# A change to a kernel

A Trainium2 kernel in Tile for eight cores. Each change is traced through the code before it is run; then its result is given, and at the end why.

## The inputs

From the reference program:

~~~python
D_MODEL = 1024
BATCH = 1
SEQ = 1024
DEPTH = 1
D_MIX = D_MODEL
HEAD_DIM = 64
N_ATT_HEADS = 8
D_ATT = N_ATT_HEADS * HEAD_DIM
N_GM_GROUPS = 8
GM_GROUP_DIM = 64
D_GM = N_GM_GROUPS * GM_GROUP_DIM
BLOCK = 128
CHUNK = 128
D_IN = 3 * D_ATT + N_ATT_HEADS + 2 * D_GM
D_FF = ((8 * D_MODEL // 3 + 255) // 256) * 256
PLE_DIM = 256
EPS = 1e-6
NEG_INF = -1e30
kernel_name = "hybrid_fox_gmlp_sandwich_ple"
_drawn_inputs = setup_float32
def setup_float32(seed: int = 0) -> dict:
    key = jax.random.key(0)
    ks = jax.random.split(key, 20)
    L = DEPTH
    f32 = jnp.float32
    def nrm(k, shape, scale):
        return jax.random.normal(k, shape, f32) * scale
    def gain(k, shape):
        return 1.0 + 0.05 * jax.random.normal(k, shape, f32)
    return {
        "x": jax.random.normal(ks[0], (BATCH, SEQ, D_MODEL), f32),
        "p": jax.random.normal(ks[1], (DEPTH, BATCH, SEQ, PLE_DIM), f32),
        "mix_pre_norm": gain(ks[2], (L, D_MODEL)),
        "mix_post_norm": gain(ks[3], (L, D_MODEL)),
        "w_in": nrm(ks[4], (L, D_MODEL, D_IN), D_MODEL ** -0.5),
        "b_forget": jax.random.uniform(ks[5], (L, N_ATT_HEADS), f32, 2.0, 6.0),
        "gm_v_norm": gain(ks[6], (L, D_GM)),
        "gm_w_s": nrm(ks[7], (L, N_GM_GROUPS, CHUNK, CHUNK), 0.5 * CHUNK ** -0.5),
        "gm_b_s": 1.0 + 0.05 * jax.random.normal(ks[8], (L, N_GM_GROUPS, CHUNK), f32),
        "mix_out_norm": gain(ks[9], (L, D_MIX)),
        "w_out": nrm(ks[10], (L, D_MIX, D_MODEL), D_MIX ** -0.5),
        "ffn_pre_norm": gain(ks[11], (L, D_MODEL)),
        "ffn_post_norm": gain(ks[12], (L, D_MODEL)),
        "w_ffn_in": nrm(ks[13], (L, D_MODEL, 2 * D_FF), D_MODEL ** -0.5),
        "w_ffn_out": nrm(ks[14], (L, D_FF, D_MODEL), D_FF ** -0.5),
        "w_ple": nrm(ks[15], (L, PLE_DIM, D_MODEL), PLE_DIM ** -0.5),
        "ple_norm": gain(ks[16], (L, D_MODEL)),
        "w_ple_gate": nrm(ks[17], (L, D_MODEL, D_MODEL), D_MODEL ** -0.5),
    }
def setup_float32(seed=0):
    import zlib
    import numpy as np
    out = dict(_drawn_inputs(seed))
    spreads = {}
    factors = {'gm_v_norm': 19.009, 'ple_norm': 3.853, 'gm_b_s': 5.955, 'ffn_post_norm': 2.842}
    for name, (base, spread) in spreads.items():
        noise = np.random.default_rng([zlib.crc32(name.encode()), seed]).standard_normal(out[name].shape)
        drawn = base * np.exp(spread * noise) if base else spread * noise
        out[name] = __import__('jax').numpy.asarray(drawn.astype(out[name].dtype))
    for name, factor in factors.items():
        out[name] = (out[name] * factor).astype(out[name].dtype)
    return out
def setup_inputs():
    return {k: jnp.asarray(v).astype(jnp.bfloat16) for k, v in setup_float32(0).items()}
~~~

## The kernel

This version passes the check below.

~~~python
from contextlib import ExitStack
from concourse import bass, mybir
from concourse.libnrt import PhysicalAddress, get_dma_mask_from_physical, logical_to_physical_core_id
BF = mybir.dt.bfloat16
F32 = mybir.dt.float32
I32 = mybir.dt.int32
AF = mybir.ActivationFunctionType
ALU = mybir.AluOpType
AX = mybir.AxisListType
EPS = 1e-6
ALL8 = ("core_a", "core_b", "hbm")
POOL = mybir.EngineType.Pool
RSQRT = AF.Abs_reciprocal_sqrt
NCH = 4
CW = 1024 // NCH
def input_shard_spec():
    return {
        "p": (None, None, ALL8, None),
        "b_forget": (None, ALL8),
        "gm_w_s": (None, ALL8, None, None),
        "gm_b_s": (None, ALL8, None),
        "gm_v_norm": (None, ALL8),
        "w_ffn_out": (None, "hbm", None),
    }
def _phys(arm, r):
    return logical_to_physical_core_id(arm.logical - arm.logical % 8 + r, arm.node_id_4 & 1, trn_type="TRN2")
def kernel(tc, ins, outs):
    nc = tc.nc
    V, S, G, T = nc.vector, nc.scalar, nc.gpsimd, nc.tensor
    x = ins["x"][0]
    out = outs[0][0]
    with ExitStack() as st:
        sb = st.enter_context(tc.sbuf_pool(name="sb", bufs=1))
        wk = st.enter_context(tc.sbuf_pool(name="wk", bufs=2))
        ps = st.enter_context(tc.psum_pool(name="ps", bufs=8))
        stA = ExitStack()
        pA = stA.enter_context(tc.sbuf_pool(name="pA", bufs=1))
        def bank(name, shape=(128, 512), dt=F32):
            return ps.tile(list(shape), dt, name=name, tag="ps")
        def ld(o, i, **kw):
            nc.sync.dma_start(out=o, in_=i, **kw)
        rcv = [sb.tile([128, 8, 64], BF, name=f"rcv{h}") for h in range(2)]
        hx = sb.tile([128, 2, 8, 128], BF, name="hx")
        prc = [sb.tile([128, 512], BF, name=f"prc{n}") for n in range(2)]
        fin = [sb.tile([128, 8, CW], BF, name=f"fin{j}") for j in range(NCH)]
        ident = sb.tile([128, 128], BF, name="ident")
        V.memset(ident[:], 0.0)
        G.affine_select(out=ident[:], in_=ident[:], compare_op=ALU.not_equal, fill=1.0, base=0, pattern=[[-1, 128]], channel_multiplier=1)
        eps_t = sb.tile([128, 1], F32, name="eps_t")
        V.memset(eps_t[:], EPS)
        xs = pA.tile([128, 8, 1024], BF, name="xs")
        winA = pA.tile([128, 8, 129], BF, name="winA")
        winB = pA.tile([128, 8, 192], BF, name="winB")
        w_in = ins["w_in"][0]
        for b in range(2):
            S.dma_start(out=xs[:, b, :], in_=x[b * 128:(b + 1) * 128, :])
        pid = nc.sync.partition_id()
        qkv = w_in[:, 0:1536].rearrange("(p k) (t c) -> p k t c", p=128, t=3)
        uv = w_in[:, 1544:2568].rearrange("(p k) (t c) -> p k t c", p=128, t=2)
        ff = w_in[:, 1536:1544].rearrange("(p k) t -> p k t", p=128)
        for t in range(2):
            ld(winA[:, :, t * 64:(t + 1) * 64], qkv[:, :, t, bass.ds(pid * 64, 64)])
        ld(winA[:, :, 128:129], ff[:, :, bass.ds(pid, 1)], allow_slow_non_contiguous=True)
        gpre = pA.tile([128, 8], BF, name="gpre")
        ld(gpre[:], ins["mix_pre_norm"][0].rearrange("(p k) -> p k", p=128))
        for b in range(2, 8):
            ld(xs[:, b, :], x[b * 128:(b + 1) * 128, :])
        for t in range(2):
            ld(winB[:, :, t * 64:(t + 1) * 64], uv[:, :, t, bass.ds(pid * 64, 64)])
        ld(winB[:, :, 128:192], qkv[:, :, 2, bass.ds(pid * 64, 64)])
        bfg = pA.tile([128, 1], BF, name="bfg")
        ld(bfg[:], ins["b_forget"][0].partition_broadcast(128))
        S.preload_act_table(RSQRT)
        gws = pA.tile([128, 128], BF, name="gws")
        ld(gws[:], ins["gm_w_s"][0, 0])
        gbs = pA.tile([128, 1], BF, name="gbs")
        ld(gbs[:], ins["gm_b_s"][0].rearrange("o p -> p o"), allow_slow_non_contiguous=True)
        gvn = pA.tile([128, 64], BF, name="gvn")
        ld(gvn[:], ins["gm_v_norm"][0].partition_broadcast(128))
        wo = sb.tile([128, 8, 1024], BF, name="wo")
        wos = ins["w_out"][0].rearrange("(k p) n -> p k n", p=128)
        for c in range(0, 8, 2):
            ld(wo[:, c:c + 2, :], wos[:, c:c + 2, :])
        gmix = sb.tile([128, 8], BF, name="gmix")
        ld(gmix[:], ins["mix_out_norm"][0].rearrange("(k p) -> p k", p=128), allow_slow_non_contiguous=True)
        gffn = sb.tile([128, 8], BF, name="gffn")
        ld(gffn[:], ins["ffn_pre_norm"][0].rearrange("(p k) -> p k", p=128))
        xo = sb.tile([128, 1024], BF, name="xo")
        ld(xo[:], x[bass.ds(pid * 128, 128), :])
        gpost = sb.tile([128, 1024], BF, name="gpost")
        ld(gpost[:], ins["mix_post_norm"][0].partition_broadcast(128))
        po = sb.tile([128, 256], BF, name="po")
        ld(po[:], ins["p"][0, 0])
        wple = sb.tile([128, 2, 1024], BF, name="wple")
        ld(wple[:], ins["w_ple"][0].rearrange("(k p) n -> p k n", p=128))
        gple = sb.tile([128, 1024], BF, name="gple")
        ld(gple[:], ins["ple_norm"][0].partition_broadcast(128))
        hp = pid % 2
        w1 = sb.tile([128, 8, 2, 1408], BF, name="w1")
        w1s = ins["w_ffn_in"][0].rearrange("(p k) (t c) -> p k t c", p=128, t=2)
        def ldw1(lo, hi):
            for t in range(2):
                ld(w1[:, :, t, lo:hi], w1s[:, :, t, bass.ds(hp * 1408 + lo, hi - lo)])
        ldw1(0, 256)
        ldw1(256, 512)
        ldw1(512, 768)
        ldw1(768, 1024)
        ldw1(1024, 1280)
        ldw1(1280, 1408)
        qT = pA.tile([128, 1024], BF, name="qT")
        kT = pA.tile([128, 1024], BF, name="kT")
        G.memset(qT[64:128, :], 0.0)
        G.memset(kT[64:128, :], 0.0)
        V.memset(qT[64:67, :], 1.0)
        V.memset(kT[96:97, :], 1.0)
        m1 = pA.tile([128, 128], BF, name="m1")
        G.memset(m1[:], 0.0)
        G.affine_select(out=m1[:], in_=m1[:], compare_op=ALU.is_ge, fill=-1e30, base=0, pattern=[[-1, 128]], channel_multiplier=1)
        m2 = pA.tile([128, 128], BF, name="m2")
        G.memset(m2[:], 0.0)
        G.affine_select(out=m2[:], in_=m2[:], compare_op=ALU.is_ge, fill=-1e30, base=0, pattern=[[1, 128]], channel_multiplier=-1)
        tri = pA.tile([128, 128], F32, name="tri")
        G.memset(tri[:], 1.0)
        G.affine_select(out=tri[:], in_=tri[:], compare_op=ALU.is_ge, fill=0.0, base=0, pattern=[[1, 128]], channel_multiplier=-1)
        onesf = pA.tile([128, 128], F32, name="onesf")
        G.memset(onesf[:], 1.0)
        ones8 = pA.tile([128, 8], F32, name="ones8")
        G.memset(ones8[:], 1.0)
        chl = pA.tile([128, 8, 67], BF, name="chl")
        G.memset(chl[:], 0.0)
        mng = pA.tile([128, 8, 97], BF, name="mng")
        G.memset(mng[:], 0.0)
        nat = pA.tile([128, 8, 194], BF, name="nat")
        G.memset(nat[:, :, 192:193], 1.0)
        for j in range(NCH):
            G.memset(fin[j][:], 0.0)
        cc = st.enter_context(tc.collective(replica_groups=[list(range(8))], shared_outs=[rcv[0][:], rcv[1][:], hx[:], prc[0][:], prc[1][:]] + [f[:] for f in fin], sems=5 + NCH))
        def to_pair(dst, src, sem):
            for arm in tc.SwitchCoreId([POOL], n=128):
                pa = PhysicalAddress.from_phys(_phys(arm, (arm.logical % 8) ^ 1))
                cc.remote_dma(dst, src, remote_sem=sem, pid=pa.pnc, routing_id=pa.rid, dma_engine_mask=0xFFFF)
        xT = pA.tile([128, 8, 1024], BF, name="xT")
        ssq = pA.tile([128, 8], F32, name="ssq")
        rs = pA.tile([128, 8], F32, name="rs")
        fl = pA.tile([128, 8], F32, name="fl")
        qkn = pA.tile([128, 8, 128], BF, name="qkn")
        def rb(ap, n, w):
            return ap.unsqueeze(2).broadcast_to([128, n, w])
        def blk(b):
            return slice(b * 128, (b + 1) * 128)
        def xpose(b):
            junk = wk.tile([128, 1024], BF, name="junk")
            S.activation(junk[:], xs[:, b, :], AF.Square, scale=1.0 / 32, accum_out=ssq[:, b:b + 1])
            if b % 2:
                S.activation(rs[:, b - 1:b + 1], ssq[:, b - 1:b + 1], RSQRT, bias=eps_t[:, 0:1])
            tp = bank("tp", (128, 8, 128), BF)
            xv = xs[:, b, :].rearrange("p (c k) -> p k c", k=8)
            for k in range(8):
                T.transpose(tp[:, k, :], xv[:, k, :], ident[:])
            V.tensor_copy(xT[:, :, blk(b)], tp[:])
        zb = {}
        def zAq(pr):
            p2 = slice(2 * pr, 2 * pr + 2)
            zv = zb[pr][:].rearrange("p (a c) -> p a c", a=2)
            V.tensor_tensor(qkn[:, p2, :], zv[:, :, 0:128], rb(rs[:, p2], 2, 128), op=ALU.mult)
        def zA(b, q=True):
            if b % 2 == 0:
                zb[b // 2] = bank("zt")
            zv = zb[b // 2][:].rearrange("p (a c) -> p a c", a=2)
            for k in range(8):
                T.matmul(zv[:, b % 2, 0:129], lhsT=xT[:, k, blk(b)], rhs=winA[:, k, :], start=(k == 0), stop=(k == 7))
            if b % 2 == 1:
                p2 = slice(b - 1, b + 1)
                V.tensor_tensor(fl[:, p2], zv[:, :, 128], rs[:, p2], op=ALU.mult)
                if q:
                    zAq(b // 2)
        def tqk(pr):
            tq = bank("tq", (128, 2, 128), BF)
            for i in range(2):
                T.transpose(tq[:, i, :], qkn[:, 2 * pr + i, :], ident[:])
            cs = slice(pr * 256, (pr + 1) * 256)
            V.tensor_scalar(qT[0:64, cs], tq[0:64, :, :].rearrange("p a c -> p (a c)"), 0.125, None, op0=ALU.mult)
            V.tensor_copy(kT[0:64, cs], tq[64:128, :, :].rearrange("p a c -> p (a c)"))
        zbB = {}
        x2 = pA.tile([128, 8, 128], BF, name="x2")
        t1 = pA.tile([128, 8, 128], BF, name="t1")
        def zB(b):
            if b % 2 == 0:
                zbB[b // 2] = bank("ztB")
            zv = zbB[b // 2][:, 0:384].rearrange("p (a c) -> p a c", a=2)
            for k in range(8):
                T.matmul(zv[:, b % 2, :], lhsT=xT[:, k, blk(b)], rhs=winB[:, k, :], start=(k == 0), stop=(k == 7))
        def zBe(b):
            zv = zbB[b // 2][:, 0:384].rearrange("p (a c) -> p a c", a=2)
            S.activation(nat[:, b, 0:192], zv[:, b % 2, :], AF.Copy, scale=rs[:, b:b + 1])
            S.activation(x2[:, b, :], zv[:, b % 2, 0:128], AF.Square, scale=rs[:, b:b + 1])
        def gt_(pr):
            p2 = slice(2 * pr, 2 * pr + 2)
            V.scalar_tensor_tensor(t1[:, p2, :], x2[:, p2, :], 1.0 / 0.044715, nat[:, p2, 0:128], op0=ALU.add, op1=ALU.mult)
        g2 = pA.tile([128, 8, 128], F32, name="g2")
        mu = pA.tile([128, 8], F32, name="mu")
        cen = pA.tile([128, 8, 64], F32, name="cen")
        sq = pA.tile([128, 8, 64], F32, name="sq")
        def gtanh(hf):
            hs_ = slice(4 * hf, 4 * hf + 4)
            S.activation(x2[:, hs_, :], t1[:, hs_, :], AF.Tanh, scale=0.7978845608 * 0.044715)
        def gmean(hf):
            hs_ = slice(4 * hf, 4 * hf + 4)
            G.tensor_tensor(t1[:, hs_, :], x2[:, hs_, :], nat[:, hs_, 0:128], op=ALU.mult)
            G.tensor_tensor(g2[:, hs_, :], t1[:, hs_, :], nat[:, hs_, 0:128], op=ALU.add)
        def gmu(hf):
            hs_ = slice(4 * hf, 4 * hf + 4)
            V.reduce_sum(mu[:, hs_], g2[:, hs_, 64:128], axis=AX.X)
            G.tensor_scalar(mu[:, hs_], mu[:, hs_], 1.0 / 64, None, op0=ALU.mult)
            G.tensor_tensor(cen[:, hs_, :], g2[:, hs_, 64:128], rb(mu[:, hs_], 4, 64), op=ALU.subtract)
            G.tensor_tensor(sq[:, hs_, :], cen[:, hs_, :], cen[:, hs_, :], op=ALU.mult)
            G.tensor_tensor(cen[:, hs_, :], cen[:, hs_, :], gvn[:].unsqueeze(1).broadcast_to([128, 4, 64]), op=ALU.mult)
        var = pA.tile([128, 8], F32, name="var")
        ry = pA.tile([128, 8], F32, name="ry")
        ra_ = pA.tile([128, 8], F32, name="ra_")
        vn = pA.tile([128, 8, 64], BF, name="vn")
        def newton_steps(y, a, xx, n=2):
            st_ = [lambda: V.tensor_scalar(y.bitcast(I32), xx.bitcast(I32), 1, None, op0=ALU.logical_shift_right),
                   lambda: V.tensor_scalar(y.bitcast(I32), y.bitcast(I32), -1, 0x5F3759DF, op0=ALU.mult, op1=ALU.add)]
            for it in range(n):
                st_ += [lambda: V.tensor_tensor(a, y, y, op=ALU.mult),
                        lambda: V.tensor_tensor(a, a, xx, op=ALU.mult),
                        lambda: V.tensor_scalar(a, a, -0.5, 1.5, op0=ALU.mult, op1=ALU.add),
                        lambda: V.tensor_tensor(y, y, a, op=ALU.mult)]
            return st_
        def newton(y, a, xx, n=2):
            for f in newton_steps(y, a, xx, n):
                f()
        def gvar(hf):
            hs_ = slice(4 * hf, 4 * hf + 4)
            return [lambda: V.reduce_sum(var[:, hs_], sq[:, hs_, :], axis=AX.X),
                    lambda: V.tensor_scalar(var[:, hs_], var[:, hs_], 1.0 / 64, 4 * EPS, op0=ALU.mult, op1=ALU.add)] + newton_steps(ry[:, hs_], ra_[:, hs_], var[:, hs_]) + [
                    lambda: G.tensor_tensor(vn[:, hs_, :], cen[:, hs_, :], rb(ry[:, hs_], 4, 64), op=ALU.mult)]
        wsrc = pA.tile([128, 512], BF, name="wsrc")
        V.memset(wsrc[:], 0.0)
        def warm(n):
            wb = bank("wb")
            for _ in range(n):
                T.matmul(wb[:], lhsT=wsrc[:, 0:128], rhs=wsrc[:], start=True, stop=True)
        man = st.enter_context(tc.manual_schedule(engines={mybir.EngineType.PE, mybir.EngineType.Activation, mybir.EngineType.DVE}))
        warm(6)
        xpose(0)
        xpose(1)
        warm(3)
        gpref = pA.tile([128, 8], F32, name="gpref")
        V.tensor_copy(gpref[:], gpre[:])
        for k in range(4):
            V.tensor_scalar(winA[:, k, :], winA[:, k, :], gpref[:, k:k + 1], None, op0=ALU.mult)
        for k in range(4, 8):
            S.activation(winA[:, k, :], winA[:, k, :], AF.Copy, scale=gpref[:, k:k + 1])
        bff = pA.tile([128, 1], F32, name="bff")
        V.tensor_copy(bff[:], bfg[:])
        xpose(2)
        zA(0)
        xpose(3)
        zA(1)
        xpose(4)
        zA(2)
        xpose(5)
        tqk(0)
        zA(3)
        xpose(6)
        zA(4)
        xpose(7)
        tqk(1)
        S.preload_act_table_set("natural_log_exp_and_others")
        for k in range(3):
            S.activation(winB[:, k, :], winB[:, k, :], AF.Copy, scale=gpref[:, k:k + 1])
        zA(5)
        zA(6)
        tqk(2)
        zA(7, False)
        V.tensor_scalar(fl[:], fl[:], bff[:, 0:1], None, op0=ALU.add)
        ab = pA.tile([128, 8], F32, name="ab")
        V.scalar_tensor_tensor(ab[:], fl[:], -1.0, fl[:], op0=ALU.mult, op1=ALU.min)
        zAq(3)
        tqk(3)
        for k in range(3, 6):
            V.tensor_scalar(winB[:, k, :], winB[:, k, :], gpref[:, k:k + 1], None, op0=ALU.mult)
        G.tensor_tensor(winB[:, 6:8, :], winB[:, 6:8, :], rb(gpre[:, 6:8], 2, 192), op=ALU.mult)
        gwm = pA.tile([128, 128], BF, name="gwm")
        G.affine_select(out=gwm[:], in_=gws[:], compare_op=ALU.is_ge, fill=0.0, base=0, pattern=[[-1, 128]], channel_multiplier=1)
        zB(0)
        ex = pA.tile([128, 8], F32, name="ex")
        S.activation(ex[:], ab[:], AF.Exp)
        l1 = pA.tile([128, 8], F32, name="l1")
        S.activation(l1[:], ex[:], AF.Ln, bias=1.0)
        S.preload_act_table_set("exp_and_others")
        zB(1)
        lf = pA.tile([128, 8], F32, name="lf")
        V.scalar_tensor_tensor(lf[:], fl[:], 0.0, l1[:], op0=ALU.min, op1=ALU.subtract)
        lx = pA.tile([128, 9], F32, name="lx")
        V.memset(lx[:, 0:1], 0.0)
        V.tensor_tensor_scan(lx[:, 1:9], ones8[:], lf[:], 0.0, op0=ALU.mult, op1=ALU.add)
        zBe(0)
        zBe(1)
        cps = bank("cps")
        T.matmul(cps[:, 0:8], lhsT=tri[:], rhs=lf[:], start=True, stop=False)
        T.matmul(cps[:, 0:8], lhsT=onesf[:], rhs=lx[:, 0:8], start=False, stop=True)
        V.tensor_scalar(chl[:, :, 64], cps[:, 0:8], -1.0, None, op0=ALU.mult)
        c1 = pA.tile([128, 8], F32, name="c1")
        V.scalar_tensor_tensor(c1[:], cps[:, 0:8], -1.0, chl[:, :, 64], op0=ALU.mult, op1=ALU.subtract)
        V.tensor_copy(chl[:, :, 65], c1[:])
        V.tensor_tensor(chl[:, :, 66], c1[:], chl[:, :, 65], op=ALU.subtract)
        zB(2)
        cr = [bank(f"cr{q}", (128, 512), BF) for q in range(2)]
        for j in range(8):
            T.transpose(cr[j // 4][0:67, blk(j % 4)], chl[:, j, :], ident[:])
        V.tensor_copy(kT[64:67, 0:512], cr[0][64:67, :])
        S.copy(kT[64:67, 512:1024], cr[1][64:67, :])
        snd = [sb.tile([128, 8, 64], BF, name=f"snd{h}") for h in range(2)]
        def a2a(h):
            inc = cc.remote_dma_broadcast_einops(rcv[h][:], snd[h][:], remote_sem=cc.sems[(0, 4 + NCH)[h]], rearrange="R p S c -> S p R c")
            cc.wait_inc(cc.sems[(0, 4 + NCH)[h]], inc, acquire=[rcv[h][:]])
        mx = pA.tile([128, 8, 2], F32, name="mx")
        def p1(i, c):
            h = i // 4
            n = min(512, (i + 1) * 128 - c * 512)
            s1 = bank("s1")
            diag = c == h
            T.matmul(s1[:, 0:n], lhsT=qT[0:96, blk(i)], rhs=kT[0:96, c * 512:c * 512 + n], start=True, stop=not diag)
            if diag:
                T.matmul(s1[:, n - 128:n], lhsT=ident[:], rhs=m1[:], start=False, stop=True)
            V.reduce_max(mx[:, i, c:c + 1], s1[:, 0:n], axis=AX.X)
        mrow = {}
        def mneg(h):
            mo_ = mng[:, 4 * h:4 * h + 4, 96]
            if h == 0:
                V.tensor_scalar(mo_, mx[:, 0:4, 0], -1.0, None, op0=ALU.mult)
            else:
                mm = pA.tile([128, 4], F32, name="mm")
                V.tensor_tensor(mm[:], mx[:, 4:8, 0], mx[:, 4:8, 1], op=ALU.max)
                V.tensor_scalar(mo_, mm[:], -1.0, None, op0=ALU.mult)
        def mtr(h):
            mr = bank("mr", (128, 512), BF)
            for i in range(4):
                T.transpose(mr[0:97, blk(i)], mng[:, h * 4 + i, :], ident[:])
            V.tensor_copy(qT[96:97, h * 512:(h + 1) * 512], mr[96:97, :])
        wT = [pA.tile([128, 4 * h + 4, 512], BF, name=f"wT{h}") for h in range(2)]
        def p2(h, j):
            lo = max(j * 128, h * 512)
            hi = h * 512 + 512
            s2 = bank("s2")
            diag = j >= 4 * h
            T.matmul(s2[:, 0:hi - lo], lhsT=kT[0:97, blk(j)], rhs=qT[0:97, lo:hi], start=True, stop=not diag)
            if diag:
                T.matmul(s2[:, 0:128], lhsT=ident[:], rhs=m2[:], start=False, stop=True)
            S.activation(wT[h][:, j, lo - h * 512:512], s2[:, 0:hi - lo], AF.Exp)
        avb = {}
        def pv(h, js):
            if h not in avb:
                avb[h] = bank("av")
            avv = avb[h][:, 0:260].rearrange("p (i c) -> p i c", i=4)
            for j in js:
                for i in range(max(0, j - 4 * h), 4):
                    T.matmul(avv[:, i, :], lhsT=wT[h][:, j, blk(i)], rhs=nat[:, j, 128:193], start=(j == 0 and i == 0), stop=(j == 4 * h + 3))
        def pvn(h):
            avv = avb[h][:, 0:260].rearrange("p (i c) -> p i c", i=4)
            rc = wk.tile([128, 4], F32, name="rc")
            V.reciprocal(rc[:], avv[:, :, 64])
            V.tensor_tensor(snd[0][:, 4 * h:4 * h + 4, :], avv[:, :, 0:64], rb(rc[:], 4, 64), op=ALU.mult)
        zB(3)
        p1(0, 0)
        p1(1, 0)
        p1(2, 0)
        p1(3, 0)
        zBe(2)
        zBe(3)
        gt_(0)
        mneg(0)
        p1(4, 0)
        zB(4)
        gt_(1)
        mtr(0)
        gtanh(0)
        gmean(0)
        p1(5, 0)
        p2(0, 0)
        p2(0, 1)
        zB(5)
        p1(6, 0)
        p2(0, 2)
        p2(0, 3)
        zBe(4)
        zBe(5)
        p1(7, 0)
        zB(6)
        gmu(0)
        p1(4, 1)
        zB(7)
        gt_(2)
        p1(5, 1)
        zBe(6)
        zBe(7)
        p1(6, 1)
        gt_(3)
        gtanh(1)
        p1(7, 1)
        mneg(1)
        gmean(1)
        v0 = gvar(0)
        v0.pop(0)()
        v0.pop(0)()
        pv(0, range(4))
        mtr(1)
        v0.pop(0)()
        p2(1, 0)
        p2(1, 1)
        pvn(0)
        for f in v0:
            f()
        gmu(1)
        for j in range(2, 8):
            p2(1, j)
            pv(1, [j - 2])
        pv(1, [6, 7])
        for f in gvar(1):
            f()
        pvn(1)
        a2a(0)
        gt = bank("gt", (128, 128), BF)
        T.transpose(gt[:], gwm[:], ident[:])
        gwT = pA.tile([128, 128], BF, name="gwT")
        V.tensor_scalar(gwT[:], gt[:], 0.5, None, op0=ALU.mult)
        gbf = pA.tile([128, 1], F32, name="gbf")
        V.tensor_scalar(gbf[:], gbs[:], 0.5, None, op0=ALU.mult)
        gmp = bank("gmp")
        T.matmul(gmp[:], lhsT=gwT[:], rhs=vn[:].rearrange("p a c -> p (a c)"), start=True, stop=True)
        V.scalar_tensor_tensor(snd[1][:], gmp[:].rearrange("p (a c) -> p a c", a=8), gbf[:, 0:1], g2[:, :, 0:64], op0=ALU.add, op1=ALU.mult)
        a2a(1)
        stA.close()
        pB = st.enter_context(tc.sbuf_pool(name="pB", bufs=1))
        w2 = pB.tile([128, 11, 1024], BF, name="w2")
        w2s = ins["w_ffn_out"][0].rearrange("(k p) n -> p k n", p=128)
        for (lo, hi) in ((0, 2), (2, 4), (4, 6), (6, 8), (8, 10), (10, 11)):
            ld(w2[:, lo:hi, :], w2s[:, lo:hi, :])
        gpost2 = sb.tile([128, 1024], BF, name="gpost2")
        ld(gpost2[:], ins["ffn_post_norm"][0].partition_broadcast(128))
        wg = pB.tile([128, 8, 1024], BF, name="wg")
        wgs = ins["w_ple_gate"][0].rearrange("(p k) n -> p k n", p=128)
        for k in range(0, 8, 2):
            ld(wg[:, k:k + 2, :], wgs[:, k:k + 2, :])
        def rs_of(name, q0, q1):
            bz = sb.tile([128, 1], F32, name=name + "b")
            V.tensor_scalar(bz[:], q0, EPS, None, op0=ALU.add)
            r = sb.tile([128, 1], F32, name=name)
            S.activation(r[:], q1, RSQRT, bias=bz[:, 0:1])
            return r
        gmixf = sb.tile([128, 8], F32, name="gmixf")
        G.tensor_copy(gmixf[:], gmix[:])
        gffnf = sb.tile([128, 8], F32, name="gffnf")
        G.tensor_copy(gffnf[:], gffn[:])
        S.preload_act_table(RSQRT)
        pT = sb.tile([128, 2, 128], BF, name="pT")
        tpp = bank("tpp", (128, 2, 128), BF)
        for k in range(2):
            T.transpose(tpp[:, k, :], po[:, blk(k)], ident[:])
        V.tensor_copy(pT[:], tpp[:])
        es = sb.tile([128, 2], F32, name="es")
        eps_ = []
        for n in range(2):
            ep = bank("ep")
            for k in range(2):
                T.matmul(ep[:], lhsT=pT[:, k, :], rhs=wple[:, k, n * 512:(n + 1) * 512], start=(k == 0), stop=(k == 1))
            eps_.append(ep)
        mixT = pB.tile([128, 8, 128], BF, name="mixT")
        ms2 = sb.tile([128, 2], F32, name="ms2")
        r2 = sb.tile([128, 2], F32, name="r2")
        def mixt(h):
            tms = [bank(f"tm{q}", (128, 2, 128), BF) for q in range(2)]
            for c in range(4):
                tm = tms[c % 2]
                T.transpose(tm[:, c // 2, :], rcv[h][:, 2 * c:2 * c + 2, :].rearrange("p a c -> p (a c)"), ident[:])
                k = 4 * h + c
                if c % 2 == 0:
                    V.tensor_scalar(mixT[:, k, :], tm[:, c // 2, :], gmixf[:, k:k + 1], None, op0=ALU.mult)
                else:
                    S.activation(mixT[:, k, :], tm[:, c // 2, :], AF.Copy, scale=gmixf[:, k:k + 1])
            junk = wk.tile([128, 8, 64], BF, name="junk3")
            S.activation(junk[:], rcv[h][:], AF.Square, scale=512 ** -0.5, accum_out=ms2[:, h:h + 1])
            S.activation(r2[:, h:h + 1], ms2[:, h:h + 1], RSQRT, bias=eps_t[:, 0:1])
        ym = {}
        def ymm(h, n):
            ym[h, n] = bank("ym")
            for c in range(4):
                k = 4 * h + c
                T.matmul(ym[h, n][:], lhsT=mixT[:, k, :], rhs=wo[:, k, n * 512:(n + 1) * 512], start=(c == 0), stop=(c == 3))
        ysb = pB.tile([128, 1024], BF, name="ysb")
        yg = pB.tile([128, 1024], BF, name="yg")
        ysq = sb.tile([128, 2], F32, name="ysq")
        mixt(1)
        ymm(1, 0)
        ymm(1, 1)
        ta = [wk.tile([128, 512], F32, name="ta") for n in range(2)]
        for n in range(2):
            junk = wk.tile([128, 512], BF, name="junk2")
            S.activation(junk[:], eps_[n][:], AF.Square, scale=1.0 / 32, accum_out=es[:, n:n + 1])
        mixt(0)
        for n in range(2):
            sl = slice(n * 512, (n + 1) * 512)
            ymm(0, n)
            S.activation(ta[n][:], ym[1, n][:], AF.Copy, scale=r2[:, 1:2])
            V.scalar_tensor_tensor(ysb[:, sl], ym[0, n][:], r2[:, 0:1], ta[n][:], op0=ALU.mult, op1=ALU.add)
            junk = wk.tile([128, 512], BF, name="junk2")
            S.activation(junk[:], ysb[:, sl], AF.Square, scale=1.0 / 32, accum_out=ysq[:, n:n + 1])
            V.tensor_tensor(yg[:, sl], ysb[:, sl], gpost[:, sl], op=ALU.mult)
        yr = rs_of("yr", ysq[:, 0:1], ysq[:, 1:2])
        hs = pB.tile([128, 1024], BF, name="hs")
        hsq = sb.tile([128, 2], F32, name="hsq")
        for n in range(2):
            sl = slice(n * 512, (n + 1) * 512)
            V.scalar_tensor_tensor(hs[:, sl], yg[:, sl], yr[:, 0:1], xo[:, sl], op0=ALU.mult, op1=ALU.add)
            junk = wk.tile([128, 512], BF, name="junk2")
            S.activation(junk[:], hs[:, sl], AF.Square, scale=1.0 / 32, accum_out=hsq[:, n:n + 1])
        hr = rs_of("hr", hsq[:, 0:1], hsq[:, 1:2])
        hn = pB.tile([128, 1024], BF, name="hn")
        V.tensor_scalar(hn[:], hs[:], hr[:, 0:1], None, op0=ALU.mult)
        th = [bank(f"th{q}", (128, 4, 128), BF) for q in range(2)]
        hnv = hn[:].rearrange("p (c k) -> p k c", k=8)
        for k in range(8):
            T.transpose(th[k % 2][:, k // 2, :], hnv[:, k, :], ident[:])
            if k % 2 == 0:
                V.tensor_scalar(hx[:, 0, k, :], th[0][:, k // 2, :], gffnf[:, k:k + 1], None, op0=ALU.mult)
            else:
                S.activation(hx[:, 0, k, :], th[1][:, k // 2, :], AF.Copy, scale=gffnf[:, k:k + 1])
        S.preload_act_table(AF.Silu)
        to_pair(hx[:, 1, :, :], hx[:, 0, :, :], cc.sems[1])
        cc.wait_inc(cc.sems[1], 16, acquire=[hx[:, 1, :, :]])
        ee = sb.tile([128, 1], F32, name="ee")
        V.scalar_tensor_tensor(ee[:], es[:, 0:1], EPS, es[:, 1:2], op0=ALU.add, op1=ALU.add)
        er = sb.tile([128, 1], F32, name="er")
        ea = sb.tile([128, 1], F32, name="ea")
        newton(er[:], ea[:], ee[:])
        V.tensor_scalar(er[:], er[:], 0.5, None, op0=ALU.mult)
        e2 = sb.tile([128, 1024], BF, name="e2")
        for n in range(2):
            V.scalar_tensor_tensor(e2[:, n * 512:(n + 1) * 512], eps_[n][:], er[:, 0:1], gple[:, n * 512:(n + 1) * 512], op0=ALU.mult, op1=ALU.mult)
        gT = pB.tile([128, 11, 2, 128], BF, name="gT")
        def ffn_mm(pab, m, sl):
            for t in range(2):
                for k in range(8):
                    T.matmul(pab[:, t, sl, :], lhsT=w1[:, k, t, m * 128:(m + 1) * 128], rhs=hx[:, sl, k, :], start=(k == 0), stop=(k == 7))
        early = [bank("pab", (128, 2, 2, 128)) for _ in range(2)]
        for m in range(2):
            ffn_mm(early[m], m, slice(0, 1))
        for m in range(11):
            if m < 2:
                pab = early[m]
                ffn_mm(pab, m, slice(1, 2))
            else:
                pab = bank("pab", (128, 2, 2, 128))
                ffn_mm(pab, m, slice(0, 2))
            sg = wk.tile([128, 2, 128], F32, name="sg")
            S.activation(sg[:], pab[:, 0, :, :], AF.Silu)
            V.tensor_tensor(gT[:, m, :, :], sg[:], pab[:, 1, :, :], op=ALU.mult)
        prt = [pB.tile([128, 512], BF, name=f"prt{n}") for n in range(2)]
        for n in range(2):
            fp = bank("fp")
            for k in range(11):
                T.matmul(fp[:], lhsT=gT[:, k, 1, :], rhs=w2[:, k, n * 512:(n + 1) * 512], start=(k == 0), stop=(k == 10))
            (V.tensor_copy if n else S.copy)(prt[n][:], fp[:])
            to_pair(prc[n][:], prt[n][:], cc.sems[2 + n])
            cc.wait_inc(cc.sems[2 + n], 16, acquire=[prc[n][:]])
        fsq = sb.tile([128, 2], F32, name="fsq")
        fg = pB.tile([128, 1024], BF, name="fg")
        for n in range(2):
            sl = slice(n * 512, (n + 1) * 512)
            fo = bank("fo")
            for k in range(11):
                T.matmul(fo[:], lhsT=gT[:, k, 0, :], rhs=w2[:, k, sl], start=(k == 0), stop=False)
            T.matmul(fo[:], lhsT=ident[:], rhs=prc[n][:], start=False, stop=True)
            junk = wk.tile([128, 512], BF, name="junk2")
            S.activation(junk[:], fo[:], AF.Square, scale=1.0 / 32, accum_out=fsq[:, n:n + 1])
            V.tensor_tensor(fg[:, sl], fo[:], gpost2[:, sl], op=ALU.mult)
        fr = rs_of("fr", fsq[:, 0:1], fsq[:, 1:2])
        h2 = pB.tile([128, 1024], BF, name="h2")
        h2q = sb.tile([128, 2], F32, name="h2q")
        tg = bank("tg", (128, 8, 128), BF)
        h2T = pB.tile([128, 8, 128], BF, name="h2T")
        he = pB.tile([128, 1024], BF, name="he")
        for n in range(2):
            sl = slice(n * 512, (n + 1) * 512)
            V.scalar_tensor_tensor(h2[:, sl], fg[:, sl], fr[:, 0:1], hs[:, sl], op0=ALU.mult, op1=ALU.add)
        h2v = h2[:].rearrange("p (c k) -> p k c", k=8)
        for k in range(8):
            T.transpose(tg[:, k, :], h2v[:, k, :], ident[:])
        V.tensor_copy(h2T[:, 0:4, :], tg[:, 0:4, :])
        S.copy(h2T[:, 4:8, :], tg[:, 4:8, :])
        for n in range(2):
            sl = slice(n * 512, (n + 1) * 512)
            junk = wk.tile([128, 512], BF, name="junk2")
            S.activation(junk[:], h2[:, sl], AF.Square, scale=1.0 / 32, accum_out=h2q[:, n:n + 1])
            V.tensor_tensor(he[:, sl], h2[:, sl], e2[:, sl], op=ALU.add)
        h2r = rs_of("h2r", h2q[:, 0:1], h2q[:, 1:2])
        h2h = sb.tile([128, 1], F32, name="h2h")
        V.tensor_scalar(h2h[:], h2r[:], 0.5, None, op0=ALU.mult)
        for n in range(NCH):
            sl = slice(n * CW, (n + 1) * CW)
            gp = bank("gp")
            for k in range(8):
                T.matmul(gp[:, 0:CW], lhsT=h2T[:, k, :], rhs=wg[:, k, sl], start=(k == 0), stop=(k == 7))
            th_ = wk.tile([128, CW], BF, name="th_")
            S.activation(th_[:], gp[:, 0:CW], AF.Tanh, scale=h2h[:, 0:1])
            te = wk.tile([128, CW], BF, name="te")
            V.tensor_tensor(te[:], th_[:], e2[:, sl], op=ALU.mult)
            ob = pB.tile([128, CW], BF, name=f"ob{n}")
            V.tensor_tensor(ob[:], te[:], he[:, sl], op=ALU.add)
            for arm in tc.SwitchCoreId([POOL], n=128):
                me = arm.logical % 8
                pd = _phys(arm, 0)
                pa = PhysicalAddress.from_phys(pd)
                cc.remote_dma(fin[n][:, me, :], ob[:], remote_sem=cc.sems[4 + n], pid=pa.pnc, routing_id=pa.rid, dma_engine_mask=get_dma_mask_from_physical(int(arm) % 128, pd))
                if me == 0:
                    cc.wait_inc(cc.sems[4 + n], 16 * 4 + 8 * 4, acquire=[fin[n][:]])
            nc.sync.dma_start(out=out[:, sl].rearrange("(r p) c -> p r c", p=128), in_=fin[n][:])
~~~

## The check

Each version is built for the chip and then run in the instruction-level simulator with its race detector on. The run must end, and the outputs must be finite and agree with the reference within bounds. A version can fail by a data race, a semaphore race, a deadlock, NaN or inf, wrong values, a read of memory that it has not written, or a refusal by the build. The simulator fills memory that was never written with NaN and refuses most reads of bytes that still belong to an earlier tile. Tile gives a tile its slot at its first write; tiles of one tag take their slots in the order in which the code first writes them, while other ready work may be reordered; a deadlock over slots is found when the kernel is built.

## Change 1, to the kernel above

~~~diff
--- before.py
+++ after.py
@@ -104,9 +104,6 @@
         ldw1(0, 256)
         ldw1(256, 512)
         ldw1(512, 768)
-        ldw1(768, 1024)
-        ldw1(1024, 1280)
-        ldw1(1280, 1408)
         qT = pA.tile([128, 1024], BF, name="qT")
         kT = pA.tile([128, 1024], BF, name="kT")
         G.memset(qT[64:128, :], 0.0)
@@ -206,37 +203,42 @@
             S.activation(x2[:, hs_, :], t1[:, hs_, :], AF.Tanh, scale=0.7978845608 * 0.044715)
         def gmean(hf):
             hs_ = slice(4 * hf, 4 * hf + 4)
-            G.tensor_tensor(t1[:, hs_, :], x2[:, hs_, :], nat[:, hs_, 0:128], op=ALU.mult)
-            G.tensor_tensor(g2[:, hs_, :], t1[:, hs_, :], nat[:, hs_, 0:128], op=ALU.add)
+            if hf == 0:
+                G.tensor_tensor(t1[:, hs_, :], x2[:, hs_, :], nat[:, hs_, 0:128], op=ALU.mult)
+                G.tensor_tensor(g2[:, hs_, :], t1[:, hs_, :], nat[:, hs_, 0:128], op=ALU.add)
+            else:
+                V.scalar_tensor_tensor(g2[:, hs_, :], x2[:, hs_, :], 1.0, nat[:, hs_, 0:128], op0=ALU.add, op1=ALU.mult)
         def gmu(hf):
             hs_ = slice(4 * hf, 4 * hf + 4)
+            E = (G, V)[hf]
             V.reduce_sum(mu[:, hs_], g2[:, hs_, 64:128], axis=AX.X)
-            G.tensor_scalar(mu[:, hs_], mu[:, hs_], 1.0 / 64, None, op0=ALU.mult)
-            G.tensor_tensor(cen[:, hs_, :], g2[:, hs_, 64:128], rb(mu[:, hs_], 4, 64), op=ALU.subtract)
-            G.tensor_tensor(sq[:, hs_, :], cen[:, hs_, :], cen[:, hs_, :], op=ALU.mult)
+            E.tensor_scalar(mu[:, hs_], mu[:, hs_], 1.0 / 64, None, op0=ALU.mult)
+            E.tensor_tensor(cen[:, hs_, :], g2[:, hs_, 64:128], rb(mu[:, hs_], 4, 64), op=ALU.subtract)
+            E.tensor_tensor(sq[:, hs_, :], cen[:, hs_, :], cen[:, hs_, :], op=ALU.mult)
             G.tensor_tensor(cen[:, hs_, :], cen[:, hs_, :], gvn[:].unsqueeze(1).broadcast_to([128, 4, 64]), op=ALU.mult)
         var = pA.tile([128, 8], F32, name="var")
         ry = pA.tile([128, 8], F32, name="ry")
         ra_ = pA.tile([128, 8], F32, name="ra_")
         vn = pA.tile([128, 8, 64], BF, name="vn")
-        def newton_steps(y, a, xx, n=2):
+        def newton_steps(y, a, xx):
             st_ = [lambda: V.tensor_scalar(y.bitcast(I32), xx.bitcast(I32), 1, None, op0=ALU.logical_shift_right),
                    lambda: V.tensor_scalar(y.bitcast(I32), y.bitcast(I32), -1, 0x5F3759DF, op0=ALU.mult, op1=ALU.add)]
-            for it in range(n):
-                st_ += [lambda: V.tensor_tensor(a, y, y, op=ALU.mult),
-                        lambda: V.tensor_tensor(a, a, xx, op=ALU.mult),
-                        lambda: V.tensor_scalar(a, a, -0.5, 1.5, op0=ALU.mult, op1=ALU.add),
-                        lambda: V.tensor_tensor(y, y, a, op=ALU.mult)]
+            st_ += [lambda: V.tensor_tensor(a, y, y, op=ALU.mult),
+                    lambda: V.tensor_tensor(a, a, xx, op=ALU.mult),
+                    lambda: V.scalar_tensor_tensor(y, a, -3.0, y, op0=ALU.add, op1=ALU.mult),
+                    lambda: V.tensor_tensor(a, y, y, op=ALU.mult),
+                    lambda: V.tensor_tensor(a, a, xx, op=ALU.mult),
+                    lambda: V.scalar_tensor_tensor(y, a, -12.0, y, op0=ALU.add, op1=ALU.mult)]
             return st_
-        def newton(y, a, xx, n=2):
-            for f in newton_steps(y, a, xx, n):
+        def newton(y, a, xx):
+            for f in newton_steps(y, a, xx):
                 f()
         def gvar(hf):
             hs_ = slice(4 * hf, 4 * hf + 4)
             return [lambda: V.reduce_sum(var[:, hs_], sq[:, hs_, :], axis=AX.X),
-                    lambda: V.tensor_scalar(var[:, hs_], var[:, hs_], 1.0 / 64, 4 * EPS, op0=ALU.mult, op1=ALU.add)] + newton_steps(ry[:, hs_], ra_[:, hs_], var[:, hs_]) + [
-                    lambda: G.tensor_tensor(vn[:, hs_, :], cen[:, hs_, :], rb(ry[:, hs_], 4, 64), op=ALU.mult)]
-        wsrc = pA.tile([128, 512], BF, name="wsrc")
+                    lambda: V.tensor_scalar(var[:, hs_], var[:, hs_], 4.0, 1024 * EPS, op0=ALU.mult, op1=ALU.add)] + newton_steps(ry[:, hs_], ra_[:, hs_], var[:, hs_]) + [
+                    lambda: (G, V)[hf].tensor_tensor(vn[:, hs_, :], cen[:, hs_, :], rb(ry[:, hs_], 4, 64), op=ALU.mult)]
+        wsrc = sb.tile([128, 512], BF, name="wsrc")
         V.memset(wsrc[:], 0.0)
         def warm(n):
             wb = bank("wb")
@@ -253,8 +255,6 @@
             V.tensor_scalar(winA[:, k, :], winA[:, k, :], gpref[:, k:k + 1], None, op0=ALU.mult)
         for k in range(4, 8):
             S.activation(winA[:, k, :], winA[:, k, :], AF.Copy, scale=gpref[:, k:k + 1])
-        bff = pA.tile([128, 1], F32, name="bff")
-        V.tensor_copy(bff[:], bfg[:])
         xpose(2)
         zA(0)
         xpose(3)
@@ -269,23 +269,23 @@
         xpose(7)
         tqk(1)
         S.preload_act_table_set("natural_log_exp_and_others")
-        for k in range(3):
-            S.activation(winB[:, k, :], winB[:, k, :], AF.Copy, scale=gpref[:, k:k + 1])
+        G.tensor_tensor(winB[:, 0:4, :], winB[:, 0:4, :], rb(gpre[:, 0:4], 4, 192), op=ALU.mult)
         zA(5)
         zA(6)
+        bff = pA.tile([128, 1], F32, name="bff")
+        V.tensor_copy(bff[:], bfg[:])
+        for k in range(4, 8):
+            V.tensor_scalar(winB[:, k, :], winB[:, k, :], gpref[:, k:k + 1], None, op0=ALU.mult)
+        zA(7, False)
         tqk(2)
-        zA(7, False)
         V.tensor_scalar(fl[:], fl[:], bff[:, 0:1], None, op0=ALU.add)
         ab = pA.tile([128, 8], F32, name="ab")
         V.scalar_tensor_tensor(ab[:], fl[:], -1.0, fl[:], op0=ALU.mult, op1=ALU.min)
         zAq(3)
-        tqk(3)
-        for k in range(3, 6):
-            V.tensor_scalar(winB[:, k, :], winB[:, k, :], gpref[:, k:k + 1], None, op0=ALU.mult)
-        G.tensor_tensor(winB[:, 6:8, :], winB[:, 6:8, :], rb(gpre[:, 6:8], 2, 192), op=ALU.mult)
         gwm = pA.tile([128, 128], BF, name="gwm")
         G.affine_select(out=gwm[:], in_=gws[:], compare_op=ALU.is_ge, fill=0.0, base=0, pattern=[[-1, 128]], channel_multiplier=1)
         zB(0)
+        tqk(3)
         ex = pA.tile([128, 8], F32, name="ex")
         S.activation(ex[:], ab[:], AF.Exp)
         l1 = pA.tile([128, 8], F32, name="l1")
@@ -312,6 +312,7 @@
         for j in range(8):
             T.transpose(cr[j // 4][0:67, blk(j % 4)], chl[:, j, :], ident[:])
         V.tensor_copy(kT[64:67, 0:512], cr[0][64:67, :])
+        gt_(0)
         S.copy(kT[64:67, 512:1024], cr[1][64:67, :])
         snd = [sb.tile([128, 8, 64], BF, name=f"snd{h}") for h in range(2)]
         def a2a(h):
@@ -365,62 +366,69 @@
             V.reciprocal(rc[:], avv[:, :, 64])
             V.tensor_tensor(snd[0][:, 4 * h:4 * h + 4, :], avv[:, :, 0:64], rb(rc[:], 4, 64), op=ALU.mult)
         zB(3)
+        zBe(2)
+        zBe(3)
         p1(0, 0)
         p1(1, 0)
         p1(2, 0)
-        p1(3, 0)
-        zBe(2)
-        zBe(3)
-        gt_(0)
-        mneg(0)
-        p1(4, 0)
-        zB(4)
         gt_(1)
-        mtr(0)
         gtanh(0)
         gmean(0)
+        p1(3, 0)
+        p1(4, 0)
+        mneg(0)
+        zB(4)
         p1(5, 0)
+        p1(6, 0)
+        zB(5)
+        mtr(0)
+        p1(7, 0)
+        zBe(4)
+        zBe(5)
+        p1(4, 1)
+        zB(6)
         p2(0, 0)
         p2(0, 1)
-        zB(5)
-        p1(6, 0)
+        p1(5, 1)
+        gmu(0)
+        gt_(2)
         p2(0, 2)
         p2(0, 3)
-        zBe(4)
-        zBe(5)
-        p1(7, 0)
-        zB(6)
-        gmu(0)
-        p1(4, 1)
+        p1(6, 1)
         zB(7)
-        gt_(2)
-        p1(5, 1)
+        p1(7, 1)
         zBe(6)
         zBe(7)
-        p1(6, 1)
+        mneg(1)
+        v0 = gvar(0)
+        v0[0]()
+        v0[1]()
         gt_(3)
         gtanh(1)
-        p1(7, 1)
-        mneg(1)
+        pv(0, range(4))
+        pT = sb.tile([128, 2, 128], BF, name="pT")
+        tpp = bank("tpp", (128, 2, 128), BF)
+        for k in range(2):
+            T.transpose(tpp[:, k, :], po[:, blk(k)], ident[:])
+        mtr(1)
+        for j in range(5):
+            p2(1, j)
         gmean(1)
-        v0 = gvar(0)
-        v0.pop(0)()
-        v0.pop(0)()
-        pv(0, range(4))
-        mtr(1)
-        v0.pop(0)()
-        p2(1, 0)
-        p2(1, 1)
+        V.tensor_copy(pT[:], tpp[:])
+        gmu(1)
+        v1 = gvar(1)
+        v1[0]()
+        v1[1]()
         pvn(0)
-        for f in v0:
+        for f, g in zip(v1[2:-1], v0[2:-1]):
             f()
-        gmu(1)
-        for j in range(2, 8):
+            g()
+        v1[-1]()
+        v0[-1]()
+        for j in range(5, 8):
+            pv(1, [j - 5])
             p2(1, j)
-            pv(1, [j - 2])
-        pv(1, [6, 7])
-        for f in gvar(1):
-            f()
+        pv(1, range(3, 8))
         pvn(1)
         a2a(0)
         gt = bank("gt", (128, 128), BF)
@@ -435,16 +443,10 @@
         a2a(1)
         stA.close()
         pB = st.enter_context(tc.sbuf_pool(name="pB", bufs=1))
-        w2 = pB.tile([128, 11, 1024], BF, name="w2")
-        w2s = ins["w_ffn_out"][0].rearrange("(k p) n -> p k n", p=128)
-        for (lo, hi) in ((0, 2), (2, 4), (4, 6), (6, 8), (8, 10), (10, 11)):
-            ld(w2[:, lo:hi, :], w2s[:, lo:hi, :])
-        gpost2 = sb.tile([128, 1024], BF, name="gpost2")
-        ld(gpost2[:], ins["ffn_post_norm"][0].partition_broadcast(128))
-        wg = pB.tile([128, 8, 1024], BF, name="wg")
-        wgs = ins["w_ple_gate"][0].rearrange("(p k) n -> p k n", p=128)
-        for k in range(0, 8, 2):
-            ld(wg[:, k:k + 2, :], wgs[:, k:k + 2, :])
+        G.tensor_copy(w1[0:1, 0, :, 768:1408:256], rcv[1][0:1, 0, 0:6].rearrange("p (t c) -> p t c", t=2))
+        ldw1(768, 1024)
+        ldw1(1024, 1280)
+        ldw1(1280, 1408)
         def rs_of(name, q0, q1):
             bz = sb.tile([128, 1], F32, name=name + "b")
             V.tensor_scalar(bz[:], q0, EPS, None, op0=ALU.add)
@@ -456,11 +458,6 @@
         gffnf = sb.tile([128, 8], F32, name="gffnf")
         G.tensor_copy(gffnf[:], gffn[:])
         S.preload_act_table(RSQRT)
-        pT = sb.tile([128, 2, 128], BF, name="pT")
-        tpp = bank("tpp", (128, 2, 128), BF)
-        for k in range(2):
-            T.transpose(tpp[:, k, :], po[:, blk(k)], ident[:])
-        V.tensor_copy(pT[:], tpp[:])
         es = sb.tile([128, 2], F32, name="es")
         eps_ = []
         for n in range(2):
@@ -474,8 +471,9 @@
         def mixt(h):
             tms = [bank(f"tm{q}", (128, 2, 128), BF) for q in range(2)]
             for c in range(4):
+                T.transpose(tms[c % 2][:, c // 2, :], rcv[h][:, 2 * c:2 * c + 2, :].rearrange("p a c -> p (a c)"), ident[:])
+            for c in range(4):
                 tm = tms[c % 2]
-                T.transpose(tm[:, c // 2, :], rcv[h][:, 2 * c:2 * c + 2, :].rearrange("p a c -> p (a c)"), ident[:])
                 k = 4 * h + c
                 if c % 2 == 0:
                     V.tensor_scalar(mixT[:, k, :], tm[:, c // 2, :], gmixf[:, k:k + 1], None, op0=ALU.mult)
@@ -493,28 +491,29 @@
         ysb = pB.tile([128, 1024], BF, name="ysb")
         yg = pB.tile([128, 1024], BF, name="yg")
         ysq = sb.tile([128, 2], F32, name="ysq")
+        mixt(0)
+        ymm(0, 0)
+        ymm(0, 1)
+        ta = [pB.tile([128, 512], F32, name=f"ta{n}") for n in range(2)]
+        for n in range(2):
+            S.activation(ta[n][:], ym[0, n][:], AF.Copy, scale=r2[:, 0:1])
+        warm(4)
         mixt(1)
-        ymm(1, 0)
-        ymm(1, 1)
-        ta = [wk.tile([128, 512], F32, name="ta") for n in range(2)]
-        for n in range(2):
-            junk = wk.tile([128, 512], BF, name="junk2")
-            S.activation(junk[:], eps_[n][:], AF.Square, scale=1.0 / 32, accum_out=es[:, n:n + 1])
-        mixt(0)
         for n in range(2):
             sl = slice(n * 512, (n + 1) * 512)
-            ymm(0, n)
-            S.activation(ta[n][:], ym[1, n][:], AF.Copy, scale=r2[:, 1:2])
-            V.scalar_tensor_tensor(ysb[:, sl], ym[0, n][:], r2[:, 0:1], ta[n][:], op0=ALU.mult, op1=ALU.add)
+            ymm(1, n)
+            V.scalar_tensor_tensor(ysb[:, sl], ym[1, n][:], r2[:, 1:2], ta[n][:], op0=ALU.mult, op1=ALU.add)
             junk = wk.tile([128, 512], BF, name="junk2")
             S.activation(junk[:], ysb[:, sl], AF.Square, scale=1.0 / 32, accum_out=ysq[:, n:n + 1])
             V.tensor_tensor(yg[:, sl], ysb[:, sl], gpost[:, sl], op=ALU.mult)
+        warm(12)
         yr = rs_of("yr", ysq[:, 0:1], ysq[:, 1:2])
         hs = pB.tile([128, 1024], BF, name="hs")
         hsq = sb.tile([128, 2], F32, name="hsq")
         for n in range(2):
             sl = slice(n * 512, (n + 1) * 512)
-            V.scalar_tensor_tensor(hs[:, sl], yg[:, sl], yr[:, 0:1], xo[:, sl], op0=ALU.mult, op1=ALU.add)
+            V.tensor_scalar(ysb[:, sl], yg[:, sl], yr[:, 0:1], None, op0=ALU.mult)
+            V.tensor_tensor(hs[:, sl], ysb[:, sl], xo[:, sl], op=ALU.add)
             junk = wk.tile([128, 512], BF, name="junk2")
             S.activation(junk[:], hs[:, sl], AF.Square, scale=1.0 / 32, accum_out=hsq[:, n:n + 1])
         hr = rs_of("hr", hsq[:, 0:1], hsq[:, 1:2])
@@ -524,6 +523,7 @@
         hnv = hn[:].rearrange("p (c k) -> p k c", k=8)
         for k in range(8):
             T.transpose(th[k % 2][:, k // 2, :], hnv[:, k, :], ident[:])
+        for k in range(8):
             if k % 2 == 0:
                 V.tensor_scalar(hx[:, 0, k, :], th[0][:, k // 2, :], gffnf[:, k:k + 1], None, op0=ALU.mult)
             else:
@@ -531,8 +531,23 @@
         S.preload_act_table(AF.Silu)
         to_pair(hx[:, 1, :, :], hx[:, 0, :, :], cc.sems[1])
         cc.wait_inc(cc.sems[1], 16, acquire=[hx[:, 1, :, :]])
+        for n in range(2):
+            junk = wk.tile([128, 512], BF, name="junk2")
+            S.activation(junk[:], eps_[n][:], AF.Square, scale=0.5, accum_out=es[:, n:n + 1])
+        w2 = pB.tile([128, 11, 1024], BF, name="w2")
+        wg = pB.tile([128, 8, 1024], BF, name="wg")
+        G.tensor_copy(w2[0:1, 0:11:2, 0:1], hx[0:1, 1, 0, 0:6].unsqueeze(2))
+        G.tensor_copy(wg[0:1, 0:8:2, 0:1], hx[0:1, 1, 0, 0:4].unsqueeze(2))
+        w2s = ins["w_ffn_out"][0].rearrange("(k p) n -> p k n", p=128)
+        for (lo, hi) in ((0, 2), (2, 4), (4, 6), (6, 8), (8, 10), (10, 11)):
+            ld(w2[:, lo:hi, :], w2s[:, lo:hi, :])
+        gpost2 = sb.tile([128, 1024], BF, name="gpost2")
+        ld(gpost2[:], ins["ffn_post_norm"][0].partition_broadcast(128))
+        wgs = ins["w_ple_gate"][0].rearrange("(p k) n -> p k n", p=128)
+        for k in range(0, 8, 2):
+            ld(wg[:, k:k + 2, :], wgs[:, k:k + 2, :])
         ee = sb.tile([128, 1], F32, name="ee")
-        V.scalar_tensor_tensor(ee[:], es[:, 0:1], EPS, es[:, 1:2], op0=ALU.add, op1=ALU.add)
+        V.scalar_tensor_tensor(ee[:], es[:, 0:1], 256 * EPS, es[:, 1:2], op0=ALU.add, op1=ALU.add)
         er = sb.tile([128, 1], F32, name="er")
         ea = sb.tile([128, 1], F32, name="ea")
         newton(er[:], ea[:], ee[:])
~~~

### Trace

1. The diff, hunk by hunk.
 - `ldw1(768, 1024)`, `ldw1(1024, 1280)` and `ldw1(1280, 1408)` leave the prologue.
 - `gmean`, `gmu` and `gvar` put half 1 on the Vector engine. `newton_steps` is rewritten, with scaled variances. `wsrc` moves from pA to sb.
 - `bff` moves later. The `winB` scaling is split as G for k 0..3 and V for k 4..7. `tqk(2)`, `tqk(3)` and `gt_(0)` move.
 - The attention schedule is reordered. `pT`/`tpp` move into it, and two Newton chains are interleaved.
 - After `stA.close()` the w1 tail is loaded behind a Pool copy from `rcv[1]`. The w2, wg and gpost2 loads move behind Pool copies from `hx[:, 1]`.
 - `mixt` and the `th` loop do all transposes first. Half 0 now precedes half 1. `ta` goes to pB, `warm(4)` and `warm(12)` are added, and the residual is split in two.
 - `es` uses scale 0.5 and `ee` uses 256*EPS, after the pair exchange.

2. Newton arithmetic. With a = y·y·x, `(a - 3)·y` equals -2·y1, where y1 = y(1.5 - 0.5a) is the ordinary step. Then a = 4·y1²·x, and `(a - 12)·(-2·y1)` = -8·y1(y1²x - 3) = 16·y2. So the routine returns 16/sqrt(x), positive. Does the input carry the factor 256? `gvar` forms 4.0·sum + 1024·EPS, which is 256·(sum/64 + 4·EPS). `es` uses 0.5² = 0.25 = 256/1024, and `ee` adds 256*EPS. sqrt(256) = 16 cancels in both callers, so the values agree with the old ones.

3. List indices. `gvar` has 2 + 8 + 1 = 11 entries: shift, magic, six iteration steps, then vn. `v0[0]`, `v0[1]` run early, `[2:-1]` holds eight, and `zip` runs eight of each. `v1[-1]` and `v0[-1]` then write vn[:, 4:8] and vn[:, 0:4]. Each closure holds its own y, a, xx, and column ranges 0:4 and 4:8 do not overlap. All eight vn blocks exist before `gmp` reads them.

4. The half-1 GELU. The old t1 = x2·nat, g2 = t1 + nat equals the new `(x2 + 1)·nat`. In `gmu(1)` V forms mu, cen and sq, then G multiplies cen by gvn. That G write must follow V's read of cen for sq, and V's vn must follow G. All are Tile-tracked tile accesses, so Tile places the waits. Operands are SBUF tensors starting at partition 0, legal on both engines.

5. Projection scaling. `rb(gpre[:, 0:4], 4, 192)` has shape [128, 4, 192], matching winB[:, 0:4, :]. V covers 4, 5, 6, 7. All precede `zB(0)`. `bff` is written before the add to fl. `zA(5)` has already called `zAq(2)` when `tqk(2)` runs, and `zAq(3)` precedes `tqk(3)`. `tqk(3)` precedes `p1(4, 1)`, the first use of kT columns 512 and up, and also every p1 use of qT blocks 6 and 7.

6. The attention order. `gt_(0)` reads blocks 0, 1, filled by `zBe(0)`, `zBe(1)`. `gt_(1)` follows `zBe(2)`, `zBe(3)`, and `gtanh(0)` follows both. `mneg(0)` follows p1(0..3, 0), then `mtr(0)` precedes p2(0, 0). `mneg(1)` follows p1(4..7, 0) and p1(4..7, 1). `gt_(2)` follows zBe(4), zBe(5), and `gt_(3)` follows zBe(6), zBe(7). `p2(1, j)` covers 0..4 then 5..7. `pv(1)` covers 0, 1, 2, then 3..7, with `start` at j=0, i=0 and `stop` at j=7. No read precedes its producer.

7. PSUM slots under the manual order. Could a bank request wait on a later instruction? At the tightest attention point av0, tpp and mr are live, with s2 tiles drained by ACT. tpp ends at V's copy to pT; that V copy waits only for `mtr(1)` and `gmean(1)`, and neither waits for p2(1, 4). If five s2 tiles are added to av0, tpp and mr, the total is exactly 8, even undrained. The next request, av1 in `pv(1, [0])`, needs only p2(1, 0)'s exp on ACT or mr's copy, both earlier.
 V can stall in `gmu(0)` on Pool's `gmean(0)`, which needs `gtanh(0)`, already ahead on ACT. In `v0[0]` it waits on Pool's sq. No arrow points forward to PE.

8. The later banks. ep0 and ep1 stay live until e2. With tm0, tm1, ym(0,0), ym(0,1) and one wb that makes seven. `mixt(1)` takes an eighth and then needs a ninth, obtained when half 0's tm copies finish; those come first on V and ACT. The ym(0,n) tiles are freed by the ta copies, ahead on ACT. Next ym(1,0), ym(1,1) and wb need tm and wb slots already drainable. Then th and two pab banks fit. The ep tiles are freed by ACT's Squares and V's e2, which precede the Silu loop on their engines. That ordering closes no slot cycle.

9. The gating copy on w1. `768:1408:256` selects 768, 1024, 1280, so the destination is [1, 2, 3], and the source's six elements reshape to [1, 2, 3]. Are the markers left behind? `ldw1(768, 1024)`, `ldw1(1024, 1280)` and `ldw1(1280, 1408)` overwrite one column each for both t. The DMA after a Pool write of the same bytes is a tracked dependency. The read of `rcv[1]` follows `a2a(1)`, whose `wait_inc` has `acquire=[rcv[h][:]]`.

10. The w2 and wg gates. `0:11:2` gives 0, 2, 4, 6, 8, 10, six elements against `hx[0:1, 1, 0, 0:6]`; `0:8:2` gives four. Each load pair overwrites its marker, (10, 11) taking the last. The source is acquired through sems[1]. Does the SP queue wait in a circle? The w1 tail waits for rcv[1], and w2/wg for the peer's hx. Sending hx needs wo, gpost, xo, gffn, all loaded in the prologue, and none of w2, wg or the w1 tail. Both exchanges can finish, and early ffn uses only w1 columns 0:256.

11. Semaphores. The increments, counts and semaphore indices are untouched; consuming half 0 first changes only readers. Both halves keep separate semaphores.

12. The middle section. In the STT for ysb only `ym[1, n]` is in PSUM; ta is SBUF, so the Trainium skill's limit of one PSUM tensor input for VectorE in the PSUM page holds. ta holds half 0 times r2 column 0, and STT applies column 1 to half 1. Reusing ysb for yg·yr follows its Square and yg readers by Tile's tracking; it adds one bf16 rounding, small against the other bf16 steps. The `th` and `mixt` transposes write disjoint slices before evacuation, each bank tracked.

13. Lifetimes and space. `warm` is called after `stA.close()`, and wsrc now lives in sb, so its bytes remain. sb grows by 1 KiB. ta moves 4 KiB from wk to pB. pB totals about 70 KiB, below pA's roughly 76 KiB, and the whole stays near 190 KiB, under 208. pT is complete before the ep matmuls.

14. Weighing. No fault follows from the traced lines. The riskiest new accesses are the strided marker writes into w1, w2 and wg; they close because the following loads cover every marker under tracked order. Some risk remains in strided slicing and the tight slot order. The forecast is a pass.

Verdict before the run: it passes the check (chance of passing: 85 in 100).

### Result

The version passed the check.

## Why change 1 passed

A near version deadlocked:

~~~text
concourse.bass_interp.DeadlockException: Deadlock detected!
Core 0, ins I-800, BassTilePoolBoundary (release boundary of pool pA) from kernel.py::441 deadlocked waiting for instruction I-900, InstMatmult from kernel.py::244 to complete in instruction I-800
Core 0, ins I-800, BassTilePoolBoundary (release boundary of pool pA) from kernel.py::441 deadlocked waiting for instruction I-902, InstMatmult from kernel.py::244 to complete in instruction I-800
Core 0, ins I-800, BassTilePoolBoundary (release boundary of pool pA) from kernels/tile_own_62b6f
~~~

From that version to this one (the hunks that bear on the fault; 8 others are left out):

~~~diff
--- before.py
+++ after.py
@@ -220,22 +221,23 @@
         ra_ = pA.tile([128, 8], F32, name="ra_")
         vn = pA.tile([128, 8, 64], BF, name="vn")
-        def newton_steps(y, a, xx, n=2):
+        def newton_steps(y, a, xx):
             st_ = [lambda: V.tensor_scalar(y.bitcast(I32), xx.bitcast(I32), 1, None, op0=ALU.logical_shift_right),
                    lambda: V.tensor_scalar(y.bitcast(I32), y.bitcast(I32), -1, 0x5F3759DF, op0=ALU.mult, op1=ALU.add)]
-            for it in range(n):
-                st_ += [lambda: V.tensor_tensor(a, y, y, op=ALU.mult),
-                        lambda: V.tensor_tensor(a, a, xx, op=ALU.mult),
-                        lambda: V.tensor_scalar(a, a, -0.5, 1.5, op0=ALU.mult, op1=ALU.add),
-                        lambda: V.tensor_tensor(y, y, a, op=ALU.mult)]
+            st_ += [lambda: V.tensor_tensor(a, y, y, op=ALU.mult),
+                    lambda: V.tensor_tensor(a, a, xx, op=ALU.mult),
+                    lambda: V.scalar_tensor_tensor(y, a, -3.0, y, op0=ALU.add, op1=ALU.mult),
+                    lambda: V.tensor_tensor(a, y, y, op=ALU.mult),
+                    lambda: V.tensor_tensor(a, a, xx, op=ALU.mult),
+                    lambda: V.scalar_tensor_tensor(y, a, -12.0, y, op0=ALU.add, op1=ALU.mult)]
             return st_
-        def newton(y, a, xx, n=2):
-            for f in newton_steps(y, a, xx, n):
+        def newton(y, a, xx):
+            for f in newton_steps(y, a, xx):
                 f()
         def gvar(hf):
             hs_ = slice(4 * hf, 4 * hf + 4)
             return [lambda: V.reduce_sum(var[:, hs_], sq[:, hs_, :], axis=AX.X),
-                    lambda: V.tensor_scalar(var[:, hs_], var[:, hs_], 1.0 / 64, 4 * EPS, op0=ALU.mult, op1=ALU.add)] + newton_steps(ry[:, hs_], ra_[:, hs_], var[:, hs_]) + [
-                    lambda: G.tensor_tensor(vn[:, hs_, :], cen[:, hs_, :], rb(ry[:, hs_], 4, 64), op=ALU.mult)]
-        wsrc = pA.tile([128, 512], BF, name="wsrc")
+                    lambda: V.tensor_scalar(var[:, hs_], var[:, hs_], 4.0, 1024 * EPS, op0=ALU.mult, op1=ALU.add)] + newton_steps(ry[:, hs_], ra_[:, hs_], var[:, hs_]) + [
+                    lambda: (G, V)[hf].tensor_tensor(vn[:, hs_, :], cen[:, hs_, :], rb(ry[:, hs_], 4, 64), op=ALU.mult)]
+        wsrc = sb.tile([128, 512], BF, name="wsrc")
         V.memset(wsrc[:], 0.0)
         def warm(n):
~~~

The place where this change could most easily break is the use of `warm` after `stA.close()`. Before the change only `warm(6)` and `warm(3)` ran, both early, so `wsrc` in pA did no harm. Now `warm(4)` and `warm(12)` also run after the close. The protecting line is `wsrc = sb.tile([128, 512], BF, name="wsrc")`.

The near version kept `wsrc = pA.tile(...)`. Its calls of `warm` are not printed, but the matmuls in its message, I-900 and I-902, are numbered after the boundary, I-800, which points to calls written after the close. Its message names the release boundary of pool pA, from the line of `stA.close()`, waiting for I-900 and I-902, `InstMatmult` from the line of the matmul in `warm`. Those matmuls read `wsrc`, so pA cannot be released before them.

The message does not print the rest of the cycle; the order of the calls in the passing version makes it likely. PE follows the written order under `manual_schedule`, so `warm(4)` stands behind `ymm`, whose `lhsT=mixT[:, k, :]` is a pB tile. pB reuses the bytes of pA and must wait for the boundary.

The rule, from the message and the code, is that a pool's release waits for every reader of its tiles. With `wsrc` in `sb`, no late matmul reads a pA tile. The Newton lines that also differ in the printed hunk do not touch `wsrc`; the 8 hunks left out are not shown here.

The trace in hindsight. The forecast was right. Step 13 decided it: "`warm` is called after `stA.close()`, and wsrc now lives in sb, so its bytes remain." It quotes the protecting fact, but as a matter of bytes staying valid; the wait of pA's release on the late matmuls, behind pB work on PE, is not traced. Step 14 then named the marker writes into w1, w2 and wg as the riskiest accesses.

The recounts hold: 16·y2 from the Newton steps, eleven `gvar` entries, eight banks in step 7, seven before `mixt(1)` in step 8, pB at 69.5 KiB.

The pass settles step 14's doubts about strided slicing and slot order for the simulator; on a chip: not run.

To carry over. When a change adds calls of a helper after a pool is closed, check which pool holds each tile the helper reads: under a manual engine order, a reader of the closed pool standing behind work on its successor pool can block the release.
